# Keeping the first attention head's rotated queries and keys in SBUF between the projection and attention phases, with the head order of the projection rearranged

A Trainium2 kernel in raw Bass, reviewed for correctness before it was run.

## The reference

~~~python
import math
import jax, jax.numpy as jnp
from jax import lax
import numpy as np
D_MODEL = 1024
BATCH = 1
SEQ = 2048
DEPTH = 1
CHUNK = 64
Q_BLOCK = 128
D_MIX = D_MODEL
D_ATTN = D_MIX // 2
D_RWKV = D_MIX - D_ATTN
DH_A = 64
DV_A = 2 * DH_A
H_A = D_ATTN // DV_A
ROT_DIM = DH_A // 4
ROPE_THETA = 500000.0
QK_NORM_EPS = 1e-6
SUBLN_EPS = 1e-5
RWKV_HEAD = 64
H_R = D_RWKV // RWKV_HEAD
DECAY_LORA = 64
AAA_LORA = 64
GATE_LORA = 128
LN_X_EPS = 64e-5
RWKV_COLS = 3 * D_RWKV + DECAY_LORA + AAA_LORA + GATE_LORA
D_IN = 3 * D_ATTN + RWKV_COLS
N_GROUPS = 4
EXPERTS_PER_GROUP = 8
N_EXPERTS = N_GROUPS * EXPERTS_PER_GROUP
TOP_K = 2
D_EXPERT = 512
MOE_BLOCK = 128
NORM_EPS = 1e-6
kernel_name = 'hymba_diffattn_rwkv7_hmoe_block'
def rms_norm(x, g, eps):
    xf = x.astype(jnp.float32)
    y = xf * lax.rsqrt(jnp.mean(xf * xf, axis=-1, keepdims=True) + eps)
    return (y * g.astype(jnp.float32)).astype(x.dtype)
def rope_tables(seq):
    inv = ROPE_THETA ** (-jnp.arange(0, ROT_DIM, 2, dtype=jnp.float32) / ROT_DIM)
    ang = jnp.arange(seq, dtype=jnp.float32)[:, None] * inv[None, :]
    return jnp.cos(ang), jnp.sin(ang)
def partial_rope(t, cos, sin):
    half = ROT_DIM // 2
    c = cos[None, :, None, None, :].astype(t.dtype)
    s = sin[None, :, None, None, :].astype(t.dtype)
    x1 = t[..., :half]
    x2 = t[..., half:ROT_DIM]
    return jnp.concatenate([x1 * c - x2 * s, x2 * c + x1 * s, t[..., ROT_DIM:]], axis=-1)
def diff_attention(q, k, v, lam):
    b, s = q.shape[0], q.shape[1]
    nb = s // Q_BLOCK
    scale = DH_A ** -0.5
    qb = q.reshape(b, nb, Q_BLOCK, H_A, 2, DH_A).transpose(1, 0, 2, 3, 4, 5)
    key_chunk = jnp.arange(s) // CHUNK
    def one_block(args):
        q_blk, i = args
        sc = jnp.einsum('bqhcd,bkhcd->bhcqk', q_blk, k).astype(jnp.float32) * scale
        q_chunk = (i * Q_BLOCK + jnp.arange(Q_BLOCK)) // CHUNK
        allowed = key_chunk[None, :] <= q_chunk[:, None]
        sc = jnp.where(allowed, sc, jnp.finfo(jnp.float32).min)
        p = jax.nn.softmax(sc, axis=-1)
        p_diff = p[:, :, 0] - lam * p[:, :, 1]
        return jnp.einsum('bhqk,bkhe->bqhe', p_diff.astype(v.dtype), v)
    o = lax.map(one_block, (qb, jnp.arange(nb)))
    return o.transpose(1, 0, 2, 3, 4).reshape(b, s, H_A, DV_A)
def diff_attn_mixer(u, cos, sin, q_norm_g, k_norm_g, lq1, lk1, lq2, lk2, subln_g, lambda_init):
    f32 = jnp.float32
    b, s, _ = u.shape
    q = u[..., :D_ATTN].reshape(b, s, H_A, 2, DH_A)
    k = u[..., D_ATTN:2 * D_ATTN].reshape(b, s, H_A, 2, DH_A)
    v = u[..., 2 * D_ATTN:].reshape(b, s, H_A, DV_A)
    q = partial_rope(rms_norm(q, q_norm_g, QK_NORM_EPS), cos, sin)
    k = partial_rope(rms_norm(k, k_norm_g, QK_NORM_EPS), cos, sin)
    lam = (jnp.exp(jnp.sum(lq1.astype(f32) * lk1.astype(f32)))
           - jnp.exp(jnp.sum(lq2.astype(f32) * lk2.astype(f32))) + lambda_init)
    o = diff_attention(q, k, v, lam)
    o = rms_norm(o, subln_g, SUBLN_EPS) * (1.0 - lambda_init)
    return o.reshape(b, s, D_ATTN)
def rwkv7_mixer(u, shift_mu, w0, w_lora_up, a0, a_lora_up, g_lora_up, k_k, k_a, r_k, ln_x_g, ln_x_b):
    f32 = jnp.float32
    b, s, _ = u.shape
    u_prev = jnp.concatenate([jnp.zeros_like(u[:, :1]), u[:, :-1]], axis=1)
    u = u + (u_prev - u) * shift_mu
    r = u[..., :D_RWKV]
    k = u[..., D_RWKV:2 * D_RWKV]
    v = u[..., 2 * D_RWKV:3 * D_RWKV]
    o = 3 * D_RWKV
    w_lo = u[..., o:o + DECAY_LORA]
    a_lo = u[..., o + DECAY_LORA:o + DECAY_LORA + AAA_LORA]
    g_lo = u[..., o + DECAY_LORA + AAA_LORA:]
    w = -jax.nn.softplus(-(w0.astype(f32) + (jnp.tanh(w_lo) @ w_lora_up).astype(f32))) - 0.5
    decay = jnp.exp(-jnp.exp(w))
    a = jax.nn.sigmoid(a0.astype(f32) + (a_lo @ a_lora_up).astype(f32))
    g = jax.nn.sigmoid(g_lo) @ g_lora_up
    kk = (k.astype(f32) * k_k.astype(f32)).reshape(b, s, H_R, RWKV_HEAD)
    kk = kk / jnp.maximum(jnp.linalg.norm(kk, axis=-1, keepdims=True), 1e-12)
    k_mod = k.astype(f32) * (1.0 + (a - 1.0) * k_a.astype(f32))
    heads = lambda t: t.astype(f32).reshape(b, s, H_R, RWKV_HEAD)
    r_h, k_h, v_h, w_h, a_h = heads(r), heads(k_mod), heads(v), heads(decay), heads(a)
    b_h = kk * a_h
    def step(state, inp):
        r_t, w_t, k_t, v_t, kk_t, b_t = inp
        sa = jnp.einsum('bhvk,bhk->bhv', state, -kk_t)
        state = (state * w_t[:, :, None, :] + sa[..., None] * b_t[:, :, None, :]
                 + v_t[..., None] * k_t[:, :, None, :])
        return state, jnp.einsum('bhvk,bhk->bhv', state, r_t)
    tm = lambda t: jnp.moveaxis(t, 1, 0)
    state0 = jnp.zeros((b, H_R, RWKV_HEAD, RWKV_HEAD), f32)
    _, y = lax.scan(step, state0, (tm(r_h), tm(w_h), tm(k_h), tm(v_h), tm(kk), tm(b_h)))
    y = jnp.moveaxis(y, 0, 1)
    mu = jnp.mean(y, axis=-1, keepdims=True)
    var = jnp.mean(jnp.square(y - mu), axis=-1, keepdims=True)
    y = ((y - mu) * lax.rsqrt(var + LN_X_EPS)).reshape(b, s, D_RWKV)
    y = y * ln_x_g.astype(f32) + ln_x_b.astype(f32)
    bonus = jnp.sum(r_h * k_h * r_k.astype(f32).reshape(H_R, RWKV_HEAD), axis=-1, keepdims=True) * v_h
    y = (y + bonus.reshape(b, s, D_RWKV)) * g.astype(f32)
    return y.astype(u.dtype)
def hier_moe(h, w_rg, b_rg, w_re, b_re, w_gate, w_up, w_down):
    f32 = jnp.float32
    b, s, d = h.shape
    n = b * s
    t = h.reshape(n, d)
    gprob = jax.nn.softmax((t @ w_rg).astype(f32) + b_rg.astype(f32), axis=-1)
    p_group, gsel = lax.top_k(gprob, 1)
    elog = ((t @ w_re).astype(f32) + b_re.astype(f32)).reshape(n, N_GROUPS, EXPERTS_PER_GROUP)
    elog_sel = elog[jnp.arange(n), gsel[:, 0]]
    top_p, top_i = lax.top_k(jax.nn.softmax(elog_sel, axis=-1), TOP_K)
    gate = p_group * top_p / jnp.sum(top_p, axis=-1, keepdims=True)
    eid = gsel * EXPERTS_PER_GROUP + top_i
    flat_e = eid.reshape(-1)
    order = jnp.argsort(flat_e)
    sorted_e = flat_e[order]
    tok = order // TOP_K
    counts = jnp.bincount(flat_e, length=N_EXPERTS)
    padded = (counts + MOE_BLOCK - 1) // MOE_BLOCK * MOE_BLOCK
    pad_ends = jnp.cumsum(padded)
    pad_starts = pad_ends - padded
    starts = jnp.cumsum(counts) - counts
    dest = pad_starts[sorted_e] + (jnp.arange(n * TOP_K) - starts[sorted_e])
    m_pad = n * TOP_K + N_EXPERTS * MOE_BLOCK
    n_blocks = m_pad // MOE_BLOCK
    xs = jnp.zeros((m_pad, d), t.dtype).at[dest].set(t[tok])
    block_e = jnp.minimum(jnp.searchsorted(pad_ends, jnp.arange(n_blocks) * MOE_BLOCK, side='right'),
                          N_EXPERTS - 1)
    def expert_block(args):
        xb, e = args
        return (jax.nn.silu(xb @ w_gate[e]) * (xb @ w_up[e])) @ w_down[e]
    y_pad = lax.map(expert_block, (xs.reshape(n_blocks, MOE_BLOCK, d), block_e)).reshape(m_pad, d)
    dest_by_slot = jnp.zeros((n * TOP_K,), dest.dtype).at[order].set(dest)
    y_slots = y_pad[dest_by_slot].reshape(n, TOP_K, d)
    y = jnp.einsum('nkd,nk->nd', y_slots, gate.astype(y_slots.dtype))
    return y.reshape(b, s, d)
def setup_inputs(seed: int = 0) -> dict:
    key = jax.random.key(seed)
    ks = iter(jax.random.split(key, 32))
    f32 = jnp.float32
    L = DEPTH
    nrm = lambda shape, sc: jax.random.normal(next(ks), shape, f32) * sc
    uni = lambda shape, lo, hi: jax.random.uniform(next(ks), shape, f32, lo, hi)
    return {
        'x': nrm((BATCH, SEQ, D_MODEL), 1.0),
        'ln1_g': 1.0 + nrm((L, D_MODEL), 0.02),
        'w_in': nrm((L, D_MODEL, D_IN), D_MODEL ** -0.5),
        'q_norm_g': 1.0 + nrm((L, DH_A), 0.02),
        'k_norm_g': 1.0 + nrm((L, DH_A), 0.02),
        'lambda_q1': nrm((L, DH_A), 0.1),
        'lambda_k1': nrm((L, DH_A), 0.1),
        'lambda_q2': nrm((L, DH_A), 0.1),
        'lambda_k2': nrm((L, DH_A), 0.1),
        'subln_g': 1.0 + nrm((L, DV_A), 0.02),
        'shift_mu': uni((L, RWKV_COLS), 0.0, 1.0),
        'w0': uni((L, D_RWKV), -6.5, -1.5),
        'w_lora_up': nrm((L, DECAY_LORA, D_RWKV), 0.1),
        'a0': nrm((L, D_RWKV), 0.1),
        'a_lora_up': nrm((L, AAA_LORA, D_RWKV), AAA_LORA ** -0.5),
        'g_lora_up': nrm((L, GATE_LORA, D_RWKV), GATE_LORA ** -0.5),
        'k_k': 0.85 + nrm((L, D_RWKV), 0.02),
        'k_a': 1.0 + nrm((L, D_RWKV), 0.02),
        'r_k': nrm((L, D_RWKV), 0.1),
        'ln_x_g': 1.0 + nrm((L, D_RWKV), 0.02),
        'ln_x_b': nrm((L, D_RWKV), 0.02),
        'w_out': nrm((L, D_MIX, D_MODEL), D_MIX ** -0.5),
        'ln2_g': 1.0 + nrm((L, D_MODEL), 0.02),
        'w_router_group': nrm((L, D_MODEL, N_GROUPS), D_MODEL ** -0.5),
        'b_router_group': nrm((L, N_GROUPS), 0.01),
        'w_router_expert': nrm((L, D_MODEL, N_EXPERTS), D_MODEL ** -0.5),
        'b_router_expert': nrm((L, N_EXPERTS), 0.01),
        'w_exp_gate': nrm((L, N_EXPERTS, D_MODEL, D_EXPERT), D_MODEL ** -0.5),
        'w_exp_up': nrm((L, N_EXPERTS, D_MODEL, D_EXPERT), D_MODEL ** -0.5),
        'w_exp_down': nrm((L, N_EXPERTS, D_EXPERT, D_MODEL), D_EXPERT ** -0.5),
    }
def reference(x, ln1_g, w_in, q_norm_g, k_norm_g, lambda_q1, lambda_k1, lambda_q2, lambda_k2, subln_g,
              shift_mu, w0, w_lora_up, a0, a_lora_up, g_lora_up, k_k, k_a, r_k, ln_x_g, ln_x_b,
              w_out, ln2_g, w_router_group, b_router_group, w_router_expert, b_router_expert,
              w_exp_gate, w_exp_up, w_exp_down):
    cos, sin = rope_tables(x.shape[1])
    h = x
    for l in range(DEPTH):
        lambda_init = 0.8 - 0.6 * math.exp(-0.3 * l)
        u = rms_norm(h, ln1_g[l], NORM_EPS) @ w_in[l]
        o_a = diff_attn_mixer(u[..., :3 * D_ATTN], cos, sin, q_norm_g[l], k_norm_g[l],
                              lambda_q1[l], lambda_k1[l], lambda_q2[l], lambda_k2[l],
                              subln_g[l], lambda_init)
        o_b = rwkv7_mixer(u[..., 3 * D_ATTN:], shift_mu[l], w0[l], w_lora_up[l], a0[l],
                          a_lora_up[l], g_lora_up[l], k_k[l], k_a[l], r_k[l], ln_x_g[l], ln_x_b[l])
        h = h + jnp.concatenate([o_a, o_b], axis=-1) @ w_out[l]
        h = h + hier_moe(rms_norm(h, ln2_g[l], NORM_EPS), w_router_group[l], b_router_group[l],
                         w_router_expert[l], b_router_expert[l], w_exp_gate[l], w_exp_up[l],
                         w_exp_down[l])
    return h
_drawn_inputs = setup_inputs
def setup_inputs(seed=0):
    import zlib
    import numpy as np
    out = dict(_drawn_inputs(seed))
    spreads = {}
    factors = {'k_norm_g': 8.992,
     'lambda_q1': 64.0,
     'w_lora_up': 2.739,
     'a0': 2.672,
     'k_k': 10.58,
     'k_a': 3.524,
     'ln_x_g': 9.498,
     'ln_x_b': 3.942,
     'b_router_group': 18.569,
     'b_router_expert': 13.527,
     'q_norm_g': 2.687,
     'lambda_k2': 3.045,
     'subln_g': 4.393,
     'ln2_g': 3.472}
    for name, (base, spread) in spreads.items():
        noise = np.random.default_rng([zlib.crc32(name.encode()), seed]).standard_normal(out[name].shape)
        drawn = base * np.exp(spread * noise) if base else spread * noise
        out[name] = __import__('jax').numpy.asarray(drawn.astype(out[name].dtype))
    for name, factor in factors.items():
        out[name] = (out[name] * factor).astype(out[name].dtype)
    return out
~~~

## The kernel before

This version passed the check below.

Parts that the change does not touch are left out, as marked.

~~~python
from contextlib import ExitStack
import concourse.bass as bass
from concourse import mybir
import numpy as np
F32 = mybir.dt.float32
I32 = mybir.dt.int32
U32 = mybir.dt.uint32
ACT = mybir.ActivationFunctionType
ALU = mybir.AluOpType
AX = mybir.AxisListType.X
P = 128
D = 1024
S = 2048
KC = D // P
GT = 256
NG = S // GT
NT = S // P
DA = 512
H_A = 4
RW = 1792
RT = RW // P
NPAIR = 4
C = 64
NCH = S // C
CPG = GT // C
ROW = 5 * C + 1
N_IN = 3 * DA + RW
NE = 32
EPG = 8
DE = 512
BT = 64
NB = 2 * S // BT + 2 * NE
PARTS = P // BT
SEATS = NE * S // BT
TABLE = NE * S + P
E_HALF = float(np.exp(-0.5))
LAMBDA_INIT = 0.8 - 0.6 * float(np.exp(-0.3 * 0))
PC_LN1, PC_MU, PC_W0, PC_A0, PC_KK, PC_KA, PC_RK, PC_LXG, PC_LXB, PC_LN2, PC_QG, PC_KG = (
    0, 8, 22, 26, 30, 34, 38, 42, 46, 50, 58, 59)
PC_N = 60
class Pool:
    def __init__(self, nc, ctx, tag):
        self.nc, self.ctx, self.tag = nc, ctx, tag
    def sb(self, name, shape, dt=F32):
        return self.ctx.enter_context(self.nc.sbuf_tensor(f"{self.tag}_{name}", shape, dt))
    def ps(self, name, shape, dt=F32):
        return self.ctx.enter_context(self.nc.psum_tensor(f"{self.tag}_{name}", shape, dt))
    def sem(self, name):
        return self.ctx.enter_context(self.nc.semaphore(f"{self.tag}_{name}"))
# ... lines 50 to 59 left out
def link(eng, count, ins):
    count.step(ins)
    eng.wait_ge(count.sem, count.at(count.n))
def wide(ap, n):
    return ap.unsqueeze(2).broadcast_to([ap.shape[0], ap.shape[1], n])
def middle(ap, n):
    return ap.unsqueeze(1).broadcast_to([ap.shape[0], n, ap.shape[1]])
MAIN = [("mix", 12), ("mix", 13)]
for _p in range(NPAIR):
    MAIN += [("mix", 4 + _p), ("mix", _p), ("mix", 8 + _p)]
MAIN += [("v", 0)] + [("qk", _i) for _i in range(8)] + [("v", 1)]
NM = len(MAIN)
AUX_A = {j: [] for j in range(NM)}
AUX_D = {j: [] for j in range(NM)}
TURNS = {j: [] for j in range(NM)}
for _p in range(NPAIR):
    AUX_A[3 + 3 * _p] += [("g", _p)]
    AUX_A[4 + 3 * _p] += [("w", _p), ("a", _p)]
    AUX_A[6 + 3 * _p] += [("kk", _p)]
    AUX_D[7 + 3 * _p] += [("bonus", _p)]
for _i in range(8):
    AUX_A[16 + _i] += [("norm", _i)]
    TURNS[min(17 + _i, NM - 1)] += [_i]
ORDER_A = [x for j in range(NM) for x in AUX_A[j]]
ORDER_D = [x for j in range(NM) for x in AUX_D[j]]
NA, ND = len(ORDER_A), len(ORDER_D)
EXCHANGE = list(range(8, 16)) + list(range(0, 8)) + list(range(16, 32))
X_SQUARE, X_SCALE, X_TURN = {17: 0, 20: 1}, {18: 0, 21: 1}, {19: 0, 22: 1}
XT = GT // P
def project(nc, io, dr):
    with ExitStack() as ctx:
        m = Pool(nc, ctx, "pj")
        w_in = m.sb("w_in", [P, KC, N_IN])
        xnT = m.sb("xnT", [P, 2, KC, GT])
        xt = m.sb("xt", [P, XT, D])
        junk = m.sb("junk", [P, D])
        ident = m.sb("ident", [P, P])
        ones2 = m.sb("ones2", [P, P])
        cols = m.sb("cols", [P, PC_N])
        ncol = m.sb("ncol", [P, 14])
        loras = m.sb("loras", [P, 2, DA])
        cosin = m.sb("cosin", [P, 2, GT])
        reset = m.sb("reset", [P, GT])
# ... lines 103 to 123 left out
        qn = m.sb("qn", [P, 2, GT])
        m1 = m.sb("m1", [P, 2, GT])
        m2 = m.sb("m2", [P, GT])
        qo = m.sb("qo", [P, GT])
        vo = m.sb("vo", [P, DA])
        tp = m.ps("tp", [P, KC, P])
        big = [m.ps(f"big{i}", [P, 512]) for i in range(2)]
# ... lines 131 to 135 left out
        s_eps, s_warm = m.sem("eps_done"), m.sem("warm")
        s_ncol = m.sem("ncol")
        s_x = [m.sem(f"x{i}") for i in range(XT)]
        s_cs = m.sem("cs")
# ... lines 140 to 156 left out
        s_qn = m.sem("qn_done")
        s_qo = m.sem("qo_done")
        s_m1 = m.sem("m1_done")
        s_apart = m.sem("apart")
# ... lines 161 to 165 left out
        s_dve = m.sem("dve")
        o_st, o_bon, o_g, o_q, o_v = (m.sem(n) for n in ("o_st", "o_bon", "o_g", "o_q", "o_v"))
        block = ctx.enter_context(nc.Block())
        w_v = io["w_in"][0].rearrange("(k p) n -> p k n", p=P)
        aux = [(loras[:, 1, :], io["g_lora_up"][0]), (loras[0:64, 0, :], io["w_lora_up"][0]),
               (loras[64:128, 0, :], io["a_lora_up"][0]), (reset[:, :], io["c_reset"]), (ones2[:, :], io["c_ones2"])]
        N_AUX = 16 * len(aux)
        MIX = 3 * DA
        SHARES = [[(MIX + 12 * P, MIX + 14 * P)],
                 [(MIX + n * P, MIX + (n + 1) * P) for n in (4, 0, 8)],
                 [(MIX + (n + 1) * P, MIX + (n + 4) * P) for n in (4, 0, 8)],
                 [(2 * DA, 3 * DA), (0, 2 * DA)]]
        def part_of(kind, i):
            if kind != "mix":
                return 3
            return 0 if i >= 12 else 1 if i % 4 == 0 else 2
        @block.sync
        def _(sp):
            def weights(n):
                for c0, c1 in SHARES[n]:
                    sp.dma_start(w_in[:, :, c0:c1], w_v[:, :, c0:c1]).then_inc(s_w[n], 16)
            sp.dma_start(xt[:, 0, :], io["x"][0:P, :]).then_inc(s_x[0], 16)
            sp.dma_start(cols[:, :], io["cols"]).then_inc(s_first, 16)
# ... lines 189 to 200 left out
            with sp.Fori(0, NG) as g:
                sp.wait_ge(s_qo, 8 * g + 1)
                sp.dma_start(cosin[:, :, :], io["c_cosin"][:, :, bass.ds(g * GT, GT)]).then_inc(s_cs, 16)
                for j, (kind, i) in enumerate(MAIN):
                    if j in X_TURN:
                        t = X_TURN[j]
                        sp.wait_ge(s_tp, XT * (g + 1) + t + 1)
                        sp.dma_start(xt[:, t, :], io["x"][bass.ds(g * GT + 2 * GT + t * P, P), :]).then_inc(s_x[t], 16)
                    for what, p in AUX_A[j]:
                        if what == "g":
                            sp.wait_ge(s_aa_free, NA * g + ORDER_A.index((what, p)) + 3)
                            sp.dma_start(dr["g"][p, :, bass.ds(g * GT, GT)], gout[:, :]).then_inc(o_g, 16)
                        if what == "kk":
                            sp.wait_ge(s_prep, 4 * g + p + 2)
                            sp.dma_start(dr["chunks"][bass.ds(g * CPG, CPG), :, p, :].rearrange("c p n -> p c n"),
                                         st[:, :, :]).then_inc(o_st, 16)
                    for what, p in AUX_D[j]:
                        if what == "bonus":
                            sp.wait_ge(s_ad_free, ND * g + ORDER_D.index((what, p)) + 3)
                            sp.dma_start(dr["bonus"][p, :, bass.ds(g * GT, GT)], bon[:, :]).then_inc(o_bon, 16)
                    for p in TURNS[j]:
                        sp.wait_ge(s_qo, 8 * g + p + 2)
                        sp.dma_start(dr["qk"][p, :, bass.ds(g * GT, GT)], qo[:, :]).then_inc(o_q, 16)
                    if kind == "v":
                        sp.wait_ge(s_evac, NM * g + j + 3)
                        sp.dma_start(dr["v"][bass.ds(g * GT + i * P, P), :], vo[:, :]).then_inc(o_v, 16)
            for sem, n in ((o_g, 4), (o_st, 4), (o_bon, 4), (o_q, 8), (o_v, XT)):
                sp.wait_ge(sem, 16 * n * NG + 16)
            for t in range(XT):
                sp.wait_ge(s_x[t], 16 * NG + 32)
        @block.gpsimd
        def _(pool):
            with pool.Fori(0, NG) as g:
                pool.wait_ge(s_cs, 16 * g + 16)
                for p in range(8):
                    pool.wait_ge(s_qn, 8 * g + p + 3)
                    pool.wait_ge(s_qo, 8 * g + p + 1)
                    pool.tensor_tensor(m1[:, p % 2, :], qn[:, p % 2, :], cosin[:, 0, :], ALU.mult).then_inc(s_m1, 1)
        @block.tensor
        def _(pe):
# ... lines 241 to 249 left out
            def group(g, half):
                pe.wait_ge(s_xnT, XT * g + XT + 1)
                na = nd = 0
                for j, (kind, i) in enumerate(MAIN):
                    pe.wait_ge(s_evac, NM * g + j + 1)
                    part = part_of(kind, i)
                    if j == 0 or part != part_of(*MAIN[j - 1]):
                        pe.wait_ge(s_w[part], 16 * len(SHARES[part]))
                    if j == 3:
                        pe.wait_ge(s_aux, N_AUX)
                    for k in range(KC):
                        if kind == "v":
                            out, lhs, rhs = big[j % 2][:, 0:DA], xnT[:, half, k, i * P:(i + 1) * P], w_in[:, k, 2 * DA:3 * DA]
                        else:
                            c0 = 3 * DA + i * P if kind == "mix" else i * P
                            out, lhs, rhs = big[j % 2][:, 0:GT], w_in[:, k, c0:c0 + P], xnT[:, half, k, :]
                        ins = pe.matmul(out, lhs, rhs, start=(k == 0), stop=(k == KC - 1))
                    ins.then_inc(s_main, 1)
                    if j in X_TURN:
                        transpose_x(g + 1, X_TURN[j])
                    for what, p in AUX_A[j]:
                        pe.wait_ge(s_aa_free, NA * g + na + 1)
                        out = aux_a[na % 2][:, 0:GT]
                        cs = slice(p * P, (p + 1) * P)
                        if what == "w":
                            pe.wait_ge(s_tanh, g + 1)
                            lhs, rhs = loras[0:64, 0, cs], lot[0:64, 0, :]
# ... lines 277 to 282 left out
                        elif what == "kk":
                            pe.wait_ge(s_ksq, 4 * g + p + 1)
                            lhs, rhs = ones2[:, :], ksq[:, :]
                        else:
                            pe.wait_ge(s_evac, NM * g + 15 + p + 3)
                            lhs, rhs = ones2[:, :], qsq[:, p % 2, :]
# ... lines 289 to 301 left out
        def _(act):
            act.sem_inc(s_evac, 2)
            act.sem_inc(s_aa_free, 2)
            act.sem_inc(o_g, 16)
            act.sem_inc(o_v, 16)
            act.wait_ge(s_eps, 1)
            act.activation(stat[:, 1, 0:1], eps[:, :], ACT.Sqrt).then_inc(s_warm, 1)
# ... lines 309 to 323 left out
            with act.Fori(0, NG) as g:
                ch = Count(s_act, g + 1, XT)
                na = 0
                for j, (kind, i) in enumerate(MAIN):
                    act.wait_ge(s_main, NM * g + j + 2)
                    if kind == "mix":
                        act.wait_ge(s_mixed, RT * g + j + 1)
                        act.activation(ubuf[:, j % 2, :], big[j % 2][:, 0:GT], ACT.Copy).then_inc(s_evac, 1)
                    elif kind == "qk":
                        act.wait_ge(s_qn, 8 * g + i + 1)
                        act.activation(qr[:, i % 2, :], big[j % 2][:, 0:GT], ACT.Copy)
                        act.activation(qsq[:, i % 2, :], big[j % 2][:, 0:GT], ACT.Square).then_inc(s_evac, 1)
                    else:
                        act.wait_ge(o_v, 16 * XT * g + 16 * i + 16)
                        act.activation(vo[:, :], big[j % 2][:, 0:DA], ACT.Copy).then_inc(s_evac, 1)
                    if j in X_SQUARE:
                        square_x(ch, g + 1, X_SQUARE[j])
# ... lines 341 to 345 left out
                    if j == 1:
                        act.wait_ge(s_mixed, RT * g + 4)
                        act.activation(lot[:, 1, :], lo[:, 1, :], ACT.Tanh, scale=0.5).then_inc(s_eg, 1)
                    if j < 14 and j % 3 == 1 and j >= 4:
                        act.wait_ge(s_kk0, 4 * g + (j - 4) // 3 + 1)
                        act.activation(ksq[:, :], kk[:, (j - 4) // 3 % 2, :], ACT.Square).then_inc(s_ksq, 1)
# ... lines 352 to 357 left out
                    for what, p in AUX_A[j]:
                        act.wait_ge(s_aa, NA * g + na + 1)
                        src = aux_a[na % 2][:, 0:GT]
                        if what == "w":
                            act.wait_ge(s_prep, 4 * g + p + 1)
                            ins = act.activation(za[:, 0, :], src, ACT.Tanh, bias=ncol[:, p:p + 1], scale=0.5)
                        elif what == "a":
                            ins = act.activation(za[:, 1, :], src, ACT.Tanh, bias=ncol[:, 4 + p:5 + p], scale=0.5)
                        elif what == "g":
                            act.wait_ge(o_g, 64 * g + 16 * p + 16)
                            ins = act.activation(gout[:, :], src, ACT.Copy)
                        elif what == "kk":
                            ins = act.activation(kn[:, :], src, ACT.Sqrt)
                        else:
                            ins = act.activation(qrr[:, p % 2, :], src, ACT.Sqrt, bias=eps[:, :], scale=1.0 / 64)
                        ins.then_inc(s_aa_free, 1)
                        na += 1
                ch.end("project, ScalarE")
        @block.vector
        def _(dve):
            for sem, n in ((s_xnT, 1), (s_mixed, 2), (s_prep, 1), (s_qn, 2), (s_qo, 1), (s_ad_free, 2),
                           (o_st, 16), (o_bon, 16), (o_q, 16)):
                dve.sem_inc(sem, n)
            dve.memset(carry[:, :], 0.0)
            dve.memset(eps[:, :], 1e-6).then_inc(s_eps, 1)
            dve.wait_ge(s_first, 32)
            dve.tensor_scalar(ncol[:, 0:8], cols[:, PC_W0:PC_W0 + 8], 0.5, None, ALU.mult)
            dve.tensor_scalar(ncol[:, 12:13], cols[:, PC_QG:PC_QG + 1], 0.125, None, ALU.mult)
            dve.tensor_copy(ncol[:, 13:14], cols[:, PC_KG:PC_KG + 1])
            dve.tensor_scalar(ncol[:, 8:12], cols[:, PC_KA:PC_KA + 4], -1.0, 1.0, ALU.mult, ALU.add).then_inc(s_ncol, 1)
            dve.wait_ge(s_ncol, 1)
            def invert_rms(g, t):
# ... lines 390 to 395 left out
            def group(g, half):
# ... lines 397 to 400 left out
                for j, (kind, i) in enumerate(MAIN):
                    if j in X_SQUARE:
                        invert_rms(g + 1, X_SQUARE[j])
                    if j in X_TURN:
                        scale_xT(g + 1, 1 - half, X_TURN[j])
                    if kind == "mix":
                        u = ubuf[:, j % 2, :]
                        if j < 2:
                            dst = lo[:, j, :]
                        else:
                            dst = krv[:, (j - 2) // 3 % 2, (j - 2) % 3, :]
                        dve.wait_ge(s_evac, NM * g + j + 3)
# ... lines 413 to 417 left out
                        if j == 1:
                            dve.wait_ge(s_eg, g + 1)
                            dve.tensor_scalar(lot[:, 1, :], lot[:, 1, :], 0.5, 0.5, ALU.mult, ALU.add).then_inc(s_sig, 1)
                        if j >= 2 and (j - 2) % 3 == 0:
                            p = (j - 2) // 3
                            dve.wait_ge(s_mixed, RT * g + j + 3)
                            dve.tensor_scalar(kk[:, p % 2, :], dst, cols[:, PC_KK + p:PC_KK + p + 1], None,
                                              ALU.mult).then_inc(s_kk0, 1)
                    for what, p in AUX_A[j]:
                        ready = NA * g + ORDER_A.index((what, p)) + 3
                        if what == "kk":
# ... lines 429 to 433 left out
                            dve.wait_ge(s_dec, 4 * g + p + 1)
                            dve.wait_ge(o_st, 64 * g + 16 * p + 16)
                            link(dve, ch, dve.tensor_tensor(za[:, 1, :], kk[:, p % 2, :], za[:, 1, :], ALU.mult))
                            dve.scalar_tensor_tensor(st[:, :, 0:C], chunked(kk[:, p % 2, :]), -1.0,
                                                     chunked(dec[:, 1, :]), ALU.mult, ALU.mult)
                            dve.tensor_tensor(st[:, :, C:2 * C], chunked(r), chunked(dec[:, 0, :]), ALU.mult)
                            dve.tensor_tensor(st[:, :, 2 * C:3 * C], chunked(za[:, 1, :]), chunked(dec[:, 2, :]), ALU.mult)
                            dve.tensor_tensor(st[:, :, 3 * C:4 * C], chunked(kmod[:, :]), chunked(dec[:, 2, :]), ALU.mult)
                            dve.tensor_copy(st[:, :, 4 * C:5 * C], chunked(v))
                            dve.tensor_copy(st[:, :, 5 * C:5 * C + 1], chunked(dec[:, 0, :])[:, :, C - 1:C]).then_inc(s_prep, 1)
                        if what == "norm":
                            dve.wait_ge(s_aa_free, ready)
                            link(dve, ch, dve.reciprocal(qrr[:, p % 2, :], qrr[:, p % 2, :]))
                            gain = ncol[:, 12 + p // 4:13 + p // 4]
                            dve.scalar_tensor_tensor(qn[:, p % 2, :], qr[:, p % 2, :], gain, qrr[:, p % 2, :],
                                                     ALU.mult, ALU.mult).then_inc(s_qn, 1)
                    for what, p in AUX_D[j]:
                        dve.wait_ge(s_ad, ND * g + nd + 1)
                        src = aux_d[nd % 2][:, 0:GT]
                        nd += 1
                        dve.wait_ge(o_bon, 64 * g + 16 * p + 16)
                        dve.tensor_tensor(bon[:, :], src, krv[:, p % 2, 2, :], ALU.mult).then_inc(s_ad_free, 1)
                    for p in TURNS[j]:
                        if p == 0:
                            dve.wait_ge(s_cs, 16 * g + 16)
                        dve.wait_ge(s_qn, 8 * g + p + 3)
                        dve.wait_ge(s_qo, 8 * g + p + 1)
                        dve.sem_inc(s_apart, 1)
                        link(dve, ch, dve.stream_shuffle(m2[:, :], qn[:, p % 2, :], EXCHANGE))
                        link(dve, ch, dve.tensor_tensor(m2[:, :], m2[:, :], cosin[:, 1, :], ALU.mult))
                        dve.wait_ge(s_m1, 8 * g + p + 1)
                        dve.wait_ge(o_q, 128 * g + 16 * p + 16)
                        dve.tensor_tensor(qo[:, :], m1[:, p % 2, :], m2[:, :], ALU.add).then_inc(s_qo, 1)
                    for what, p in AUX_A[j]:
                        if what == "w":
                            k, r = krv[:, p % 2, 0, :], krv[:, p % 2, 1, :]
                            dve.wait_ge(s_aa_free, NA * g + ORDER_A.index(("a", p)) + 3)
                            link(dve, ch, dve.tensor_scalar(za[:, :, :], za[:, :, :], 0.5, 0.5, ALU.mult, ALU.add))
                            dve.tensor_scalar(kmod[:, :], za[:, 1, :], cols[:, PC_KA + p:PC_KA + p + 1],
                                              ncol[:, 8 + p:9 + p], ALU.mult, ALU.add)
                            dve.wait_ge(s_aux, N_AUX)
                            link(dve, ch, dve.tensor_tensor_scan(cz[:, :], reset[:, :], za[:, 0, :], 0.0, ALU.mult, ALU.add))
                            dve.tensor_tensor(za[:, 0, :], cz[:, :], za[:, 0, :], ALU.subtract).then_inc(s_scan, 1)
                            link(dve, ch, dve.tensor_tensor(kmod[:, :], k, kmod[:, :], ALU.mult))
                            dve.scalar_tensor_tensor(rk[:, :], r, cols[:, PC_RK + p:PC_RK + p + 1], kmod[:, :],
                                                     ALU.mult, ALU.mult).then_inc(s_rk, 1)
                ch.end("project, VectorE")
            for t in range(XT):
                invert_rms(0, t)
# ... lines 483 to 487 left out
UNITS = [(h * NT + i, s) for h in range(H_A) for i in range(NT) for s in range(i // 4 + 1)]
NU = len(UNITS)
NU_H = NU // H_A
SEG = 4 * P
def first_unit(t):
    return UNITS.index((t, 0))
def last_unit(t):
    return UNITS.index((t, t % NT // 4))
def width(u):
    t, s = UNITS[u]
    return min(SEG, (t % NT + 1) * P - s * SEG)
LAG = 6
RE = 8
def attention_steps():
    steps = []
    for k in range(NU + LAG + 3):
        if k < NU:
            steps += [("scores", k)]
        tile_ends = 1 <= k <= NU and (k == NU or UNITS[k][1] == 0)
        if tile_ends:
            steps += [("maxima", UNITS[k - 1][0])]
# ... lines 509 to 514 left out
        if 0 <= k + 1 - LAG < NU:
            steps += [("scale", k + 1 - LAG)]
        if 0 <= k - LAG < NU:
            steps += [("combine", k - LAG)]
        if 0 <= k - LAG - 3 < NU:
            u = k - LAG - 3
            t, s = UNITS[u]
            steps += [("values", u)] + ([("out", t)] if u == last_unit(t) else [])
    return steps
def attend(nc, io, dr, keep):
    with ExitStack() as ctx:
        m = Pool(nc, ctx, "at")
        qT = [m.sb(f"qT{x}", [P, S]) for x in range(2)]
        kT = [m.sb(f"kT{x}", [P, S]) for x in range(2)]
        vh = [m.sb(f"vh{x}", [P, NT, P]) for x in range(2)]
        ident = m.sb("ident", [P, P])
        mask = m.sb("mask", [P, 2, P])
        lams = m.sb("lams", [P, 4, 64])
        lam = m.sb("lam", [P, 8])
        sign = m.sb("sign", [P, 2])
        e = m.sb("e", [P, RE, 2, SEG])
        pd = m.sb("pd", [P, 4, SEG])
        tt = m.sb("tt", [P, 2, SEG])
        pt = m.sb("pt", [P, 2, SEG])
        nmx = m.sb("nmx", [P, RE, 2, 4])
        sums = m.sb("sums", [P, RE, 2, 4])
# ... lines 541 to 548 left out
        s_lam = m.sem("lam_chain")
        s_ld = [m.sem(f"ld{x}") for x in range(2)]
        s_ldv = [m.sem(f"ldv{x}") for x in range(2)]
        s_sc = m.sem("scores")
# ... lines 553 to 562 left out
        s_o = m.sem("o")
        s_dve = m.sem("dve")
        block = ctx.enter_context(nc.Block())
        STEPS = attention_steps()
        def after(eng, sem, n):
            if n > 0:
                eng.wait_ge(sem, n)
        @block.sync
        def _(sp):
            def load(h):
                x = h % 2
                after(sp, s_sc, NU_H * (h - 1))
                sp.dma_start(qT[x][:, :], dr["qk"][h]).then_inc(s_ld[x], 16)
                sp.dma_start(kT[x][:, :], dr["qk"][h + H_A]).then_inc(s_ld[x], 16)
                after(sp, s_pv, NU_H * (h - 1))
                sp.dma_start(vh[x][:, :, :], dr["v"][:, h * P:(h + 1) * P].rearrange("(t p) n -> p t n", p=P))\
                    .then_inc(s_ldv[x], 16)
            for dst, src in ((lams[:, :, :], io["lams"]), (mask[:, :, :], io["c_mask"]), (ident[:, :], io["c_ident"])):
                sp.dma_start(dst, src).then_inc(s_const, 16)
            load(0)
            for h in range(1, H_A):
                load(h)
        @block.tensor
        def _(pe):
            pe.wait_ge(s_const, 48)
            for kind, u in STEPS:
                if kind == "scores":
                    t, s = UNITS[u]
                    h, i, w = t // NT, t % NT, width(u)
                    if u == first_unit(h * NT):
                        pe.wait_ge(s_ld[h % 2], 32 * (h // 2) + 32)
                    after(pe, s_exp, u - 1)
                    halves = [slice(64 * c, 64 * c + 64) for c in range(2)]
                    diag = s == i // 4
                    for c, rows in enumerate(halves):
                        ins = pe.matmul(sc[u % 2][:, c, 0:w], qT[h % 2][rows, i * P:(i + 1) * P],
                                        kT[h % 2][rows, s * SEG:s * SEG + w], start=True, stop=not diag)
                    if diag:
                        for c, rows in enumerate(halves):
                            ins = pe.matmul(sc[u % 2][:, c, w - C:w], mask[rows, 0, :], mask[rows, 1, C:],
                                            start=False, stop=True)
                    ins.then_inc(s_sc, 1)
                if kind == "turn":
# ... lines 606 to 611 left out
                if kind == "values":
                    t, s = UNITS[u]
                    h, i = t // NT, t % NT
                    pe.wait_ge(s_pt, u + 1)
                    if u == first_unit(h * NT):
                        pe.wait_ge(s_ldv[h % 2], 16 * (h // 2) + 16)
                    if s == 0:
# ... lines 619 to 625 left out
        def _(act):
            act.wait_ge(s_lam, 3)
            act.activation(lam[:, 2:4], lam[:, 0:2], ACT.Exp).then_inc(s_lam, 1)
            for kind, u in STEPS:
# ... lines 630 to 637 left out
                if kind == "maxima":
                    t = u
                    n = t % NT // 4 + 1
                    act.wait_ge(s_df, t + 1)
                    act.activation(f[:, t % RE, :, 0:n], f[:, t % RE, :, 0:n], ACT.Exp).then_inc(s_f, 1)
# ... lines 643 to 657 left out
        def _(dve):
# ... lines 659 to 668 left out
            dve.wait_ge(s_sign, 1)
            ch = Count(s_dve, 0, 5 * NT * H_A)
            for kind, u in STEPS:
                if kind == "soft":
# ... lines 673 to 705 left out
SERIAL = ("s1", "s2", "s3", "y1", "y2", "y3")
PE_ORDER = ("gl", "gb", "s1", "r1", "s2", "r2", "tok", "r3", "s3", "r4", "y1", "r5", "y2", "r6", "y3", "r7", "gk", "r8")
ACT_ORDER = ("s1", "r1", "s2", "r2", "tok", "r3", "r5", "y3", "r7")
DVE_ORDER = ("gl", "gb", "r2", "r3", "r4", "s3", "r6", "gk", "r8")
# ... lines 710 to 718 left out
def recur(nc, io, dr, keep, ahead):
    with ExitStack() as ctx:
# ... lines 721 to 755 left out
        TURNS = NCH // 2 - 1
# ... lines 757 to 761 left out
        def _(sp):
# ... lines 763 to 765 left out
            for x in range(2):
                sp.dma_start(raw[:, x], dr["chunks"][x]).then_inc(s_ld[x], 16)
            ahead(sp)
            for i in range(TURNS):
                for x in range(2):
                    sp.wait_ge(s_cin, 2 * i + x + 1)
                    sp.dma_start(raw[:, x], dr["chunks"][2 * i + x + 2]).then_inc(s_ld[x], 16)
        @block.gpsimd
        def _(pool):
            for x in range(2):
                pool.wait_ge(s_ld[x], 16)
                pool.tensor_copy(cin[x][:, :, :], raw[:, x]).then_inc(s_cin, 1)
            for i in range(TURNS):
                for x in range(2):
                    pool.wait_ge(s_ld[x], 16 * i + 32)
                    pool.wait_ge(s_pe, Pieces(s_pe, PE_ORDER, 2 * i + x).after("y1"))
                    pool.wait_ge(s_dve, Pieces(s_dve, DVE_ORDER, 2 * i + x).after("s3"))
                    pool.sem_inc(s_apart2, 1)
                    pool.tensor_copy(cin[x][:, :, :], raw[:, x]).then_inc(s_cin, 1)
        HALVES = [slice(0, C), slice(C, P)]
        @block.tensor
        def _(pe):
            def half(c, x, has_pre=True, has_serial=True):
# ... lines 789 to 801 left out
                A, R, B, K, V = (slice(n * C, (n + 1) * C) for n in range(5))
                AR = slice(0, 2 * C)
                U = slice(0, C)
                if has_pre:
                    pe.wait_ge(s_cin, c + 2 if has_serial else 1)
                    every(lambda p, r: product(quarter(1)[r, p, :], cin[nx][r, p, A], cin[nx][r, p, B]))
                    every(lambda p, r: product(pairs(0)[r, p, :], cin[nx][r, p, B], cin[nx][r, p, AR]), parted=False)
# ... lines 809 to 897 left out
        def _(dve):
            def half(c, x, has_pre=True, has_serial=True):
# ... lines 900 to 910 left out
                if has_pre:
# ... lines 912 to 915 left out
                    dve.tensor_tensor(gb[nx][:, :, :], pairs(0), middle(mgb[:, :], NPAIR), ALU.mult).then_inc(s_masked, 1)
                    dve.wait_ge(s_masked, c + 2 if has_serial else 1)
                    dve.tensor_tensor(w[:, :, 0, :], gb[nx][:, :, 0:C], middle(eye[:, :], NPAIR), ALU.add).then_inc(s_dve, 1)
                    add("r2", 5, w[:, :, 0, :], q[0])
# ... lines 920 to 938 left out
NEG = -1e30
# ... lines 940 to 992 left out
def merge(nc, io, dr, keep, early, weights):
    with ExitStack() as ctx:
# ... lines 995 to 1073 left out
        def tokens(i, x):
            T = 2 * i + x
# ... lines 1076 to 1083 left out
        def _(sp):
# ... lines 1085 to 1087 left out
            def turn(i, x, prep, mean, main, late):
                T = 2 * i + x
# ... lines 1090 to 1118 left out
        def _(pool):
            pool.iota(ids[:, :], [[P, NT]], base=0, channel_multiplier=1).then_inc(s_ids, 1)
            pool.wait_ge(s_ids, 1)
            pool.tensor_scalar(rec[:, :, :, 0], wide(ids[:, :], 2), 0.0, None, ALU.add).then_inc(s_tok, 1)
            pool.wait_ge(s_tok, 1)
            pool.wait_ge(early.s_blank, 16)
            for tile in range(NT):
                pool.wait_ge(s_place, tile + 1)
                for n in range(2):
                    pool.indirect_dma_start(dr["table"], bass.IndirectOffsetOnAxis(slot[:, tile, n:n + 1], 0),
                                            rec[:, tile, n, :], None).then_inc(o_sc, 16)
            pool.wait_ge(o_sc, 16 * 2 * NT)
            pool.wait_ge(s_seat, 1)
            seats = dr["table"].rearrange("(n t) w -> n (t w)", t=BT)
            for n in range(2):
                pool.indirect_dma_start(keep["tb"][:, n, :, :].rearrange("p t w -> p (t w)"), None, seats,
                                        bass.IndirectOffsetOnAxis(keep["seat"][:, n:n + 1], 0)).then_inc(keep["s_tb"][n], 16)
        @block.tensor
        def _(pe):
            def project_tile(i, x, t, between=None):
                T = 2 * i + x
# ... lines 1140 to 1158 left out
            def rank(tile):
                pe.wait_ge(s_picked, min(tile // 2 * 2 + 2, NT) if tile < NT - 2 else tile + 1)
                if tile == NT - 1:
                    pe.wait_ge(s_place, tile)
# ... lines 1163 to 1187 left out
            def turn(i, x, prep, mean, main, late):
                T = 2 * i + x
# ... lines 1190 to 1218 left out
            turns(pe, turn)
            pe.wait_ge(s_seen, NT + 1)
            pe.matmul(pr[:, 256:256 + NE], ones[:, :], seen[:, NT % 3, :], start=True, stop=True).then_inc(s_count, 1)
        @block.scalar
        def _(act):
# ... lines 1224 to 1229 left out
            def norm_h(i, x, t):
                T = 2 * i + x
# ... lines 1232 to 1239 left out
            def turn(i, x, prep, mean, main, late):
                T = 2 * i + x
# ... lines 1242 to 1276 left out
        def _(dve):
# ... lines 1278 to 1282 left out
            def add_x(i, x, t):
                T = 2 * i + x
# ... lines 1285 to 1359 left out
            def turn(i, x, prep, mean, main, late):
                T = 2 * i + x
# ... lines 1362 to 1411 left out
                if prep:
# ... lines 1413 to 1417 left out
                    link(dve.tensor_tensor(yf, yf, bg[:, z, 0], ALU.add))
                    dve.tensor_tensor(mix[:, z, NPAIR:, :], yf, bg[:, z, 1], ALU.mult).then_inc(s_mix, 1)
                if main:
                    invert_sd(2 * T + 1, 1)
# ... lines 1422 to 1436 left out
def experts(nc, io, dr, keep, weights):
    with ExitStack() as ctx:
# ... lines 1439 to 1441 left out
        HD = D // 2
        HE = DE // 2
# ... lines 1444 to 1510 left out
        LAST = 2 * S - 1
        @block.gpsimd
        def _(pool):
# ... lines 1514 to 1516 left out
            def next_x(b):
                pool.wait_ge(s_x, 16 * b + 16)
                pool.sem_inc(s_apart, 1)
                pool.tensor_copy(idx[:, :], rows[:, bass.ds(b + 2, 1)]).then_inc(s_idx, 1)
                pool.wait_ge(s_idx, b + 1)
                pool.sem_inc(s_apart, 1)
# ... lines 1523 to 1525 left out
            def rows_acc(b, x):
                pool.tensor_copy(ida[:, :], rows[:, bass.ds(b, 1)]).then_inc(s_ida, 1)
                pool.wait_ge(s_ida, b + 1)
                pool.sem_inc(s_apart, 1)
                pool.indirect_dma_start(acc[x][:, :], None, out2, bass.IndirectOffsetOnAxis(ida[:, 0:1], 0),
                                        bounds_check=LAST, oob_is_err=False).then_inc(s_acc[x], 16)
            def scatter(b, x):
                pool.wait_ge(o_y, 16 * b + 32)
                pool.sem_inc(s_apart, 1)
                pool.tensor_copy(idy[:, :], rows[:, bass.ds(b, 1)]).then_inc(s_idy, 1)
                pool.wait_ge(s_idy, b + 1)
                pool.sem_inc(s_apart, 1)
# ... lines 1538 to 1664 left out
        def _(dve):
            gain = cols[:, PC_LN2:PC_LN2 + KC].rearrange("p (h k) -> p k h", h=2)
            def copy_x():
                dve.tensor_tensor(xT[:, :, :].rearrange("p k (h t) -> p k h t", t=BT),
                                  px[:, :, :].rearrange("p k (h t) -> p k h t", t=BT),
                                  gain.unsqueeze(3).broadcast_to([P, 4, 2, BT]), ALU.mult).then_inc(s_xT, 1)
            def gated(b):
                dve.wait_ge(s_sg, b + 1)
# ... lines 1673 to 1675 left out
            def add(b, x, turn):
                dve.wait_ge(s_py, b + 1)
                dve.wait_ge(s_acc[x], 16 * turn + 16)
                dve.wait_ge(o_y, 16 * b + 16)
                dve.scalar_tensor_tensor(yb[x][:, :], py[:, :], gates[:, bass.ds(b, 1)], acc[x][:, :],
                                         ALU.mult, ALU.add).then_inc(s_yb, 1)
            for buf in acc:
# ... lines 1683 to 1706 left out
def build(nc, io, out):
    def scratch(name, shape, dt=F32):
        return nc.dram_tensor(name, shape, dt).ap()
    dr = {
        "qk": scratch("qk_s", [8, P, S]), "v": scratch("v_s", [S, DA]),
        "chunks": scratch("chunks_s", [NCH, P, NPAIR, ROW]),
        "hn": scratch("hn_s", [S, D]), "table": scratch("table_s", [TABLE, 2]), "spare": scratch("spare_s", [2, P, 1]),
        "bonus": scratch("bonus_s", [NPAIR, P, S]), "g": scratch("g_s", [NPAIR, P, S]),
    }
    io["out"] = out
    with ExitStack() as ctx:
        m = Pool(nc, ctx, "keep")
        keep = {
            "rec": m.sb("rec", [P, NT, 2, 2]),
            "slot": m.sb("slot", [P, NT, 2], U32),
            "seat": m.sb("seat", [P, 2], U32),
            "blocks": m.sb("blocks", [P, 2, NE], I32),
            "turns": m.sb("turns", [P, 1], I32),
        }
        project(nc, io, dr)
        keep["ident"], keep["cols"] = m.sb("ident", [P, P]), m.sb("cols", [P, PC_N])
        res = m.sb("res", [P, 2 * NT * DA + KC * D])
        keep["o"] = res[:, 0:NT * DA].rearrange("p (t n) -> p t n", n=DA)
        keep["y"] = res[:, NT * DA:2 * NT * DA].rearrange("p (a s) -> p a s", s=S)
        keep["w_out"] = res[:, 2 * NT * DA:].rearrange("p (k n) -> p k n", k=KC)
        keep["tb"] = m.sb("tb", [P, 2, BT, 2])
        keep["s_tb"] = [m.sem(f"tb{n}") for n in range(2)]
        weights = Weights(nc, io, res, ctx)
        with ExitStack() as inner:
            attend(nc, io, dr, keep)
            early = Early(nc, io, dr, keep, inner)
            recur(nc, io, dr, keep, early.ahead)
            merge(nc, io, dr, keep, early, weights)
        experts(nc, io, dr, keep, weights)
def constants():
# ... lines 1742 to 1764 left out
    return {"c_ident": np.eye(P, dtype=np.float32), "c_ones2": ones2, "c_cosin": cosin,
# ... lines 1766 to 1772 left out
            "c_blank": np.tile(np.array([S, 0], np.float32), TABLE).reshape(P, -1),
             "c_mask": mask,
            "c_eye": one(row == col), "c_mgb": mgb, "c_mgk": mgk, "c_mgl": mgl}
def kernel(**inputs):
# ... lines 1777 to 1798 left out
    io = {n: nc.dram_tensor(f"in_{n}", a.shape, mybir.dt.from_np(a.dtype), kind="ExternalInput").ap()
          for n, a in arrays.items()}
    out = nc.dram_tensor("out_0", (1, S, D), F32, kind="ExternalOutput").ap()
# ... lines 1802 to 1805 left out
~~~

## The change

Attention's first head should start without waiting for its queries and keys to return from DRAM. The projection therefore produces heads in the order `HEADS`, with query head 0 and key head 0 last. VectorE writes those two straight into a persistent SBUF tensor, `first_head`, which attention then uses as its even query and key buffers. The other six tensors still go through `qo` and `dr["qk"]`, and the semaphore counts are adjusted from eight stores per group to six.

~~~diff
--- before.py
+++ after.py
@@ -68,8 +68,9 @@
 for _p in range(NPAIR):
     MAIN += [("mix", 4 + _p), ("mix", _p), ("mix", 8 + _p)]
 MAIN += [("v", 0)] + [("qk", _i) for _i in range(8)] + [("v", 1)]
 NM = len(MAIN)
+HEADS = [1, 2, 3, 5, 6, 7, 0, 4]
 AUX_A = {j: [] for j in range(NM)}
 AUX_D = {j: [] for j in range(NM)}
 TURNS = {j: [] for j in range(NM)}
 for _p in range(NPAIR):
@@ -85,9 +86,9 @@
 NA, ND = len(ORDER_A), len(ORDER_D)
 EXCHANGE = list(range(8, 16)) + list(range(0, 8)) + list(range(16, 32))
 X_SQUARE, X_SCALE, X_TURN = {17: 0, 20: 1}, {18: 0, 21: 1}, {19: 0, 22: 1}
 XT = GT // P
-def project(nc, io, dr):
+def project(nc, io, dr, first_head):
     with ExitStack() as ctx:
         m = Pool(nc, ctx, "pj")
         w_in = m.sb("w_in", [P, KC, N_IN])
         xnT = m.sb("xnT", [P, 2, KC, GT])
@@ -218,14 +219,16 @@
                         if what == "bonus":
                             sp.wait_ge(s_ad_free, ND * g + ORDER_D.index((what, p)) + 3)
                             sp.dma_start(dr["bonus"][p, :, bass.ds(g * GT, GT)], bon[:, :]).then_inc(o_bon, 16)
                     for p in TURNS[j]:
+                        if HEADS[p] % H_A == 0:
+                            continue
                         sp.wait_ge(s_qo, 8 * g + p + 2)
-                        sp.dma_start(dr["qk"][p, :, bass.ds(g * GT, GT)], qo[:, :]).then_inc(o_q, 16)
+                        sp.dma_start(dr["qk"][HEADS[p], :, bass.ds(g * GT, GT)], qo[:, :]).then_inc(o_q, 16)
                     if kind == "v":
                         sp.wait_ge(s_evac, NM * g + j + 3)
                         sp.dma_start(dr["v"][bass.ds(g * GT + i * P, P), :], vo[:, :]).then_inc(o_v, 16)
-            for sem, n in ((o_g, 4), (o_st, 4), (o_bon, 4), (o_q, 8), (o_v, XT)):
+            for sem, n in ((o_g, 4), (o_st, 4), (o_bon, 4), (o_q, 6), (o_v, XT)):
                 sp.wait_ge(sem, 16 * n * NG + 16)
             for t in range(XT):
                 sp.wait_ge(s_x[t], 16 * NG + 32)
         @block.gpsimd
@@ -260,9 +263,9 @@
                     for k in range(KC):
                         if kind == "v":
                             out, lhs, rhs = big[j % 2][:, 0:DA], xnT[:, half, k, i * P:(i + 1) * P], w_in[:, k, 2 * DA:3 * DA]
                         else:
-                            c0 = 3 * DA + i * P if kind == "mix" else i * P
+                            c0 = 3 * DA + i * P if kind == "mix" else HEADS[i] * P
                             out, lhs, rhs = big[j % 2][:, 0:GT], w_in[:, k, c0:c0 + P], xnT[:, half, k, :]
                         ins = pe.matmul(out, lhs, rhs, start=(k == 0), stop=(k == KC - 1))
                     ins.then_inc(s_main, 1)
                     if j in X_TURN:
@@ -443,9 +446,9 @@
                             dve.tensor_copy(st[:, :, 5 * C:5 * C + 1], chunked(dec[:, 0, :])[:, :, C - 1:C]).then_inc(s_prep, 1)
                         if what == "norm":
                             dve.wait_ge(s_aa_free, ready)
                             link(dve, ch, dve.reciprocal(qrr[:, p % 2, :], qrr[:, p % 2, :]))
-                            gain = ncol[:, 12 + p // 4:13 + p // 4]
+                            gain = ncol[:, 12 + HEADS[p] // 4:13 + HEADS[p] // 4]
                             dve.scalar_tensor_tensor(qn[:, p % 2, :], qr[:, p % 2, :], gain, qrr[:, p % 2, :],
                                                      ALU.mult, ALU.mult).then_inc(s_qn, 1)
                     for what, p in AUX_D[j]:
                         dve.wait_ge(s_ad, ND * g + nd + 1)
@@ -461,10 +464,14 @@
                         dve.sem_inc(s_apart, 1)
                         link(dve, ch, dve.stream_shuffle(m2[:, :], qn[:, p % 2, :], EXCHANGE))
                         link(dve, ch, dve.tensor_tensor(m2[:, :], m2[:, :], cosin[:, 1, :], ALU.mult))
                         dve.wait_ge(s_m1, 8 * g + p + 1)
-                        dve.wait_ge(o_q, 128 * g + 16 * p + 16)
-                        dve.tensor_tensor(qo[:, :], m1[:, p % 2, :], m2[:, :], ALU.add).then_inc(s_qo, 1)
+                        if HEADS[p] % H_A == 0:
+                            out = first_head[:, HEADS[p] // H_A, bass.ds(g * GT, GT)]
+                        else:
+                            out = qo[:, :]
+                            dve.wait_ge(o_q, 96 * g + 16 * p + 16)
+                        dve.tensor_tensor(out, m1[:, p % 2, :], m2[:, :], ALU.add).then_inc(s_qo, 1)
                     for what, p in AUX_A[j]:
                         if what == "w":
                             k, r = krv[:, p % 2, 0, :], krv[:, p % 2, 1, :]
                             dve.wait_ge(s_aa_free, NA * g + ORDER_A.index(("a", p)) + 3)
@@ -523,10 +530,10 @@
     return steps
 def attend(nc, io, dr, keep):
     with ExitStack() as ctx:
         m = Pool(nc, ctx, "at")
-        qT = [m.sb(f"qT{x}", [P, S]) for x in range(2)]
-        kT = [m.sb(f"kT{x}", [P, S]) for x in range(2)]
+        qT = [keep["first_head"][:, 0, :], m.sb("qT1", [P, S])]
+        kT = [keep["first_head"][:, 1, :], m.sb("kT1", [P, S])]
         vh = [m.sb(f"vh{x}", [P, NT, P]) for x in range(2)]
         ident = m.sb("ident", [P, P])
         mask = m.sb("mask", [P, 2, P])
         lams = m.sb("lams", [P, 4, 64])
@@ -571,10 +578,11 @@
         def _(sp):
             def load(h):
                 x = h % 2
                 after(sp, s_sc, NU_H * (h - 1))
-                sp.dma_start(qT[x][:, :], dr["qk"][h]).then_inc(s_ld[x], 16)
-                sp.dma_start(kT[x][:, :], dr["qk"][h + H_A]).then_inc(s_ld[x], 16)
+                if h > 0:
+                    sp.dma_start(qT[x][:, :], dr["qk"][h]).then_inc(s_ld[x], 16)
+                    sp.dma_start(kT[x][:, :], dr["qk"][h + H_A]).then_inc(s_ld[x], 16)
                 after(sp, s_pv, NU_H * (h - 1))
                 sp.dma_start(vh[x][:, :, :], dr["v"][:, h * P:(h + 1) * P].rearrange("(t p) n -> p t n", p=P))\
                     .then_inc(s_ldv[x], 16)
             for dst, src in ((lams[:, :, :], io["lams"]), (mask[:, :, :], io["c_mask"]), (ident[:, :], io["c_ident"])):
@@ -588,10 +596,10 @@
             for kind, u in STEPS:
                 if kind == "scores":
                     t, s = UNITS[u]
                     h, i, w = t // NT, t % NT, width(u)
-                    if u == first_unit(h * NT):
-                        pe.wait_ge(s_ld[h % 2], 32 * (h // 2) + 32)
+                    if u == first_unit(h * NT) and h > 0:
+                        pe.wait_ge(s_ld[h % 2], 32 * ((h + 1) // 2))
                     after(pe, s_exp, u - 1)
                     halves = [slice(64 * c, 64 * c + 64) for c in range(2)]
                     diag = s == i // 4
                     for c, rows in enumerate(halves):
@@ -1721,10 +1729,11 @@
             "slot": m.sb("slot", [P, NT, 2], U32),
             "seat": m.sb("seat", [P, 2], U32),
             "blocks": m.sb("blocks", [P, 2, NE], I32),
             "turns": m.sb("turns", [P, 1], I32),
+            "first_head": m.sb("first_head", [P, 2, S]),
         }
-        project(nc, io, dr)
+        project(nc, io, dr, keep["first_head"])
         keep["ident"], keep["cols"] = m.sb("ident", [P, P]), m.sb("cols", [P, PC_N])
         res = m.sb("res", [P, 2 * NT * DA + KC * D])
         keep["o"] = res[:, 0:NT * DA].rearrange("p (t n) -> p t n", n=DA)
         keep["y"] = res[:, NT * DA:2 * NT * DA].rearrange("p (a s) -> p a s", s=S)
~~~

## The check

The check is the build for the chip, then a run in the instruction-level simulator with its race detector on. The run must end, and the outputs must be finite and agree with the reference within bounds. The ways it can end:

A. it passes
B. a data race: two accesses to the same memory (SBUF, PSUM or DRAM) that nothing orders, a PSUM bank conflict among them
C. a semaphore race: a wait that different increments can meet, or an increment or clear that is not ordered with a wait and can change what the wait sees
D. deadlock or hang: instructions wait on each other for ever, whether the build finds the cycle, the simulator stops, or the run times out
E. NaN or inf turns up in an output or on the way
F. wrong values: finite, but they differ from the reference by more than the check allows
G. a read of memory that was never written or still holds another tile's data, or an access out of bounds
H. the build refuses the kernel: no space, an operand or instruction that the hardware rules do not allow, or a check of the builder such as low-precision accumulation
I. the chip stops the program with an error

## The review, before the run

**Index mapping.** `HEADS = [1, 2, 3, 5, 6, 7, 0, 4]` is a permutation of 0 to 7.
- The weight column `HEADS[i] * P`, the gain `12 + HEADS[p] // 4` and the DRAM row `dr["qk"][HEADS[p], ...]` use the real head. Queries (0–3) get column 12 of `ncol` and keys (4–7) get column 13.
- Double buffers and waits still use the slot number `p`, as they should.
- Slots 6 and 7 satisfy `HEADS[p] % H_A == 0` and go to planes 0 and 1 of `first_head`.
- Eight groups of `GT` = 256 columns cover all 2048 columns, so nothing is read unwritten. Rows 0 and 4 of `dr["qk"]` are now neither written nor read.

**`o_q`.** It is seeded with 16 and gains 6 × 16 = 96 per group. Before slot p of group g, VectorE waits for `96 * g + 16 * p + 16`, which is exactly every earlier store out of `qo`. Slot 0 of the next group needs `96 * (g + 1) + 16`, so it waits for slot 5's store. The final wait is 16·6·8 + 16 = 784, equal to the total delivered.

**`s_qo`.** All eight adds still increment it, so the GpSimd wait, the `cosin` reload at `8 * g + 1` and the `m1`/`m2` reuse are unchanged. On the sync engine the `continue` skips only the store and the `s_qo` wait in front of it, and both skipped slots fall at j = 23. The `v` store after that loop is still issued. No cycle is added, and the `link` counts do not change.

**`s_ld`.** Head 0 loads nothing. The formula `32 * ((h + 1) // 2)` gives 32, 32, 64 for h = 1, 2, 3. Buffer 1 delivers 32 then 64, and buffer 0 delivers its first 32 for head 2. All three match.

**Reuse of `first_head`.** Head 2's DMA overwrites it after `after(sp, s_sc, NU_H * (h - 1))`, which for h = 2 means every head-0 score matmul has completed.

**Hand-over between blocks.** This place deserves the least trust.
- The last slot-7 write of the last group raises `s_qo` to 65, and no engine in the block waits for 65 any more. TensorE's first score matmul in `attend` waits only for `s_const`.
- Ordering therefore rests on the end of the projection's `Block`.
- The passing version already relies on that boundary. `recur` starts DMAs into SBUF that attention's engines used, with no sync wait at the end of `attend`. `keep["o"]` and `keep["y"]` cross blocks in the same way.
- Only DMAs get explicit waits at a block's end, and this path no longer has a DMA.

**Dynamic output address.** `first_head[:, HEADS[p] // H_A, bass.ds(g * GT, GT)]` is a register-addressed VectorE destination. The expert phase already runs a VectorE instruction with `gates[:, bass.ds(b, 1)]` behind register-valued waits. The offset is affine in g, ends at 2048 and is 4-byte aligned.

**Operands.** `qT[0]` and `kT[0]` become access patterns of shape [128, 2048]. Slicing them with `rows` and a column range keeps the partition step in dim 0.

**SBUF space.** `first_head` costs 16 KiB per partition.
- Projection: `w_in` takes 104 KiB, and the other visible tensors above `reset` bring this to about 140 KiB. The hidden working tiles, judged by their uses, add about 38 KiB and the tail 8 KiB. With the new tensor that is about 203 KiB, against the roughly 208 KiB the Trainium skill gives as usable (SBUF page). It is tight but fits.
- Attention: unchanged, because 16 KiB only moved from the phase to `keep`.
- `recur`, `merge` and `experts` gain 16 KiB on top of about 98 KiB of `keep`. About 94 KiB remains for their tiles. Their allocations are not all visible.

**Numerics.** The same fp32 add result goes to a different address, so values do not change. PSUM banks and accumulation flags are untouched.

Chances: A 84%, B 4%, C 1%, D 2%, E 1%, F 2%, G 1%, H 5%, I 0%.

Forecast: A

## The result

The version passed the check. It also gave the right result on a Trainium2 chip.

## Which parts matter

Each of these was run through the same check:

- the change without its part at lines 447 to 466 (from `gain = ncol[:, 12 + p // 4:13 + p // 4]`) of the kernel before: deadlocked ("DeadlockException: Deadlock detected! / simulate(): machine quiescent with 7 timeline(s) still parked — deadlock: /   core 0 I-1191: parked on SemWait { wait: SyncWait { sync_type: semaphore, id: 119, ant_name: Some("pj_mixed"), wait_mode: sem_ge_reg, wait_value: None, wait_reg: Some("Activation_tmp_1188") }, receive_overhead_ns: 8 }")
- the change without its part at lines 527 to 576 (from `qT = [m.sb(f"qT{x}", [P, S]) for x in range(2)]`) of the kernel before: was refused by the build ("AssertionError: ran out of SBUF while allocating tensor at_tt (dt.float32[128, 2, 512]); need 4096B, have 2912B (base=226432, top=229344) /   line 1810, in kernel: build(nc, io, out) /   line 1744, in build: attend(nc, io, dr, keep)")

## Why

The two runs with a part left out test the semaphore count and the space. The remaining links rest on counting and on the clean pass.

**`o_q` against six stores.** The sync engine now skips slots 6 and 7 with `if HEADS[p] % H_A == 0: continue`, so a group delivers 96 where it delivered 128. VectorE seeds `o_q` with 16 and waits for `96 * g + 16 * p + 16` before each write of `qo`. That is every earlier store and no more, and slots 6 and 7 need no wait because they do not write `qo`.

The run without the VectorE part deadlocked, and the old line `dve.wait_ge(o_q, 128 * g + 16 * p + 16)` explains it in group 0:
- After slot 5's store, `o_q` stands at 16 + 6·16 = 112. Slot 6 asks for 112 and passes. Slot 7, also in `TURNS[23]`, asks for 128 and stops.
- The sync engine skips slots 6 and 7 and goes on to group 1. Its next `qo` store lies behind `sp.wait_ge(s_qo, 8 * g + 1)`, which is 9.
- `s_qo` is 1 + 7 = 8, because slot 7's add never ran. Each waits for the other.

The message names ScalarE parked on `pj_mixed`. That fits an engine starved downstream, since VectorE never starts group 1. Which `s_mixed` wait it was cannot be told, because some lines are left out.

That part also holds the gain index. With the old `p // 4`, slot 3 (key head 5) would take the query gain and slot 6 (query head 0) the key gain. That would give wrong values with no stall. The deadlock came first, so this is not run.

**SBUF space.** `first_head` adds 2·2048·4 = 16384 B to `keep`. Attention gives the same amount back because `qT[0]` and `kT[0]` are now views of it.
- Without that part both copies exist, and the build refuses `at_tt`: need 4096B, have 2912B, base=226432.
- Subtracting 16384 puts the same tensor at about 210048 in the accepted version. That leaves 19296 B up to the top of 229344.
- The projection also carries the extra 16 KiB. It fits because the build accepted it.

**`s_ld`.** Head 0 loads no queries or keys, so buffer 1's count reaches 32 and then 64 for heads 1 and 3, and buffer 0's reaches 32 for head 2. `32 * ((h + 1) // 2)` gives 32, 32, 64.

Had TensorE kept its head-0 wait, it would stop in front of the first scores. In the sync engine's code, the first query and key load into buffer 0 comes at head 2, behind 40 score units that TensorE has not issued. That would be a hang (not run).

**Reuse of `first_head`.** The load for head 2 waits for `s_sc` ≥ `NU_H` = 40, which is all of head 0's scores. The count rises on the last matmul of each unit.

**Hand-over between phases.** The last slot-7 add takes `s_qo` to 65, and no visible wait asks for more than 64. TensorE in `attend` waits only for `s_const` before its first read of `first_head`, which covers columns 0 to 127. The columns of that last add, 1792 to 2047, are first read at tile 14, behind `after(pe, s_exp, u - 1)`, whose increments are in lines left out. As far as the visible lines go, the end of the projection's `Block` has to order the two. The race detector raised nothing and the values were right. The runs do not show which mechanism ordered them.

The column order, the sync skip, the final `o_q` total and the TensorE wait were not left out one at a time.

## On a chip

This version was also run on a Trainium2 chip and gave the right result there, so the simulator pass does not stand alone. What one run leaves open is the timing margin at the hand-over from VectorE's last write of `first_head` to TensorE's first read of those columns, which in the visible lines rests on the end of the `Block`; nothing shown describes how that end waits.

## The review in hindsight

The forecast of A was right. The deciding step was the `o_q` count: 96 per group, with each slot waiting for "exactly every earlier store out of `qo`". The run that kept the old wait deadlocked, as that count implies.

The space argument also held. "16 KiB only moved from the phase to `keep`" is what the refused build confirms from the other side. The 208 KiB budget is consistent with the message. The visible tensors of `keep` and `attend` up to `pd`, with both copies, sum to 209828 B. The base of 226432 is 16604 above that, which is a 16 KiB reserve plus 220 B.

The weakest support was the projection total, where about 38 KiB was judged from uses because the allocations are left out. The review said so and put 5% on H. It named the block hand-over as least trusted and argued from existing use of the boundary. The pass agrees, without showing the mechanism.

## What to carry to other kernels

When some of a loop's stores are dropped, recompute every wait on their semaphore: the per-trip stride, the in-trip offset and the final total. The run that kept the old wait deadlocked; by the count this is already in the first group, where slot 7 asks for 128 and only 112 arrives, before the old stride matters. When a buffer moves to a longer-lived scope, check that the phase that used it gives the same bytes back, because holding both copies was refused by the build. When slots are reordered, separate the indices that follow the slot from those that follow the item, since a gain picked by slot would cause no stall.
